# A change to a kernel

A Trainium2 kernel in raw Bass. Each change is traced through the code before it is run; then its result is given, and at the end why.

## The inputs

From the reference program:

~~~python
D_MODEL = 1024
BATCH = 1
SEQ = 1024
DEPTH = 1
CHUNK = 64
Q_BLOCK = 128
HEAD_DIM = 64
DA_HEADS = 4
DA_VDIM = 2 * HEAD_DIM
DA_QK_WIDTH = DA_HEADS * 2 * HEAD_DIM
DA_WIDTH = DA_HEADS * DA_VDIM
SB_HEADS = 8
SB_WIDTH = SB_HEADS * HEAD_DIM
MIX_WIDTH = DA_WIDTH + SB_WIDTH
IN_WIDTH = 2 * DA_QK_WIDTH + DA_WIDTH + 3 * SB_WIDTH
ROPE_THETA = 500000.0
ROPE_DIM = HEAD_DIM // 4
PEER_HEADS = 8
PEER_QDIM = 256
PEER_HALF = PEER_QDIM // 2
N_KEYS = 128
N_EXPERTS = N_KEYS * N_KEYS
PEER_TOPK = 16
PEER_TOKEN_BLOCK = 128
EPS = 1e-6
kernel_name = "hybrid_diffattn_stickbreaking_peer"
_drawn_inputs = setup_inputs
def setup_inputs(seed: int = 0) -> dict:
    key = jax.random.key(seed)
    ks = jax.random.split(key, 12)
    f32 = jnp.float32
    nrm = lambda k, shp, sc: jax.random.normal(k, shp, f32) * sc
    return {
        "x": nrm(ks[0], (BATCH, SEQ, D_MODEL), 1.0),
        "norm1_g": 1.0 + nrm(ks[1], (DEPTH, D_MODEL), 0.02),
        "w_in": nrm(ks[2], (DEPTH, D_MODEL, IN_WIDTH), D_MODEL ** -0.5),
        "da_qk_norm_g": 1.0 + nrm(ks[3], (DEPTH, 2, HEAD_DIM), 0.02),
        "da_lambda": nrm(ks[4], (DEPTH, 4, HEAD_DIM), 0.1),
        "da_subln_g": 1.0 + nrm(ks[5], (DEPTH, DA_VDIM), 0.02),
        "w_out": nrm(ks[6], (DEPTH, MIX_WIDTH, D_MODEL), MIX_WIDTH ** -0.5),
        "norm2_g": 1.0 + nrm(ks[7], (DEPTH, D_MODEL), 0.02),
        "peer_wq": nrm(ks[8], (DEPTH, D_MODEL, PEER_HEADS * PEER_QDIM), D_MODEL ** -0.5),
        "peer_keys": nrm(ks[9], (DEPTH, PEER_HEADS, 2, N_KEYS, PEER_HALF), PEER_HALF ** -0.5),
        "peer_u": nrm(ks[10], (DEPTH, N_EXPERTS, D_MODEL), D_MODEL ** -0.5),
        "peer_v": nrm(ks[11], (DEPTH, N_EXPERTS, D_MODEL), PEER_HEADS ** -0.5),
    }
def setup_inputs(seed=0):
    import zlib
    import numpy as np
    out = dict(_drawn_inputs(seed))
    spreads = {}
    factors = {'da_lambda': 126.824, 'da_subln_g': 2.898, 'norm2_g': 4.259}
    for name, (base, spread) in spreads.items():
        noise = np.random.default_rng([zlib.crc32(name.encode()), seed]).standard_normal(out[name].shape)
        drawn = base * np.exp(spread * noise) if base else spread * noise
        out[name] = __import__('jax').numpy.asarray(drawn.astype(out[name].dtype))
    for name, factor in factors.items():
        out[name] = (out[name] * factor).astype(out[name].dtype)
    return out
~~~

## The kernel

This version passes the check below. Parts that the changes do not touch are left out, as marked.

~~~python
import concourse.bass as bass
from concourse import mybir
from contextlib import ExitStack
F = mybir.dt.float32
R = mybir.dt.float32r
U32 = mybir.dt.uint32
ACT = mybir.ActivationFunctionType
ALU = mybir.AluOpType
AX = mybir.AxisListType
P = 128
T = 1024
D = 1024
C = D // P
TB = T // P
HALF = 512
PEER_HEADS = 8
K = 16
NK = 128
PICKS = PEER_HEADS * K
GB = 2
TD = T - GB * P
LOW = -3.0e38
EPS = 1e-6
def project(nc, a_hi, a_lo, ident, cos_d, sin_d, x_d, norm_g_d, w_d, qk_g_d, q_hi_d, q_lo_d, k_hi_d, k_lo_d,
            v_d, mask_raw, mask, unit, lam, sub_g, mask_da_d, mask_sb_d, lam_d, sub_g_d, first_pair, pair_in):
    G = 6
    ITEMS = 8
    HD = 64
    NH = HALF // HD
    ROT = HD // 4 // 2
    with ExitStack() as c:
        def sb(name, shape, dt=F):
            return c.enter_context(nc.sbuf_tensor(name, shape, dt))
        def sem(name):
            return c.enter_context(nc.semaphore(name))
        qk = sb("qk", [P, 2, TB, HALF])
        w_raw = sb("w_raw", [P, C, HALF])
        w_hi = sb("w_hi", [P, 2, C, HALF], R)
        w_lo = sb("w_lo", [P, 2, C, HALF], R)
        x = qk[:, 1].rearrange("p (r h) n -> p r (h n)", h=2)
        gain = sb("gain", [P, D])
        qk_gain = sb("qk_gain", [P, 2, HD])
        cos = sb("cos", [P, TB, ROT])
        sin = sb("sin", [P, TB, ROT])
        spare = sb("spare", [P, 4, TB // 2 * NH * ROT])
        sq = sb("sq", [P, 2, HALF])
        st = gain.rearrange("p (s n) -> p s n", s=2)
        st_hi = sb("st_hi", [P, 2, HALF], R)
        st_lo = sb("st_lo", [P, 2, HALF], R)
        ss = sb("ss", [P, TB])
        rstd = sb("rstd", [P, TB])
        qk_ss = sb("qk_ss", [P, 2, TB, NH])
        qk_rstd = sb("qk_rstd", [P, 2, TB, NH])
        neg_half = sb("neg_half", [P, TB * NH])
        tr_ps = c.enter_context(nc.psum_tensor("tr_ps", [P, 2, C, P], F))
        pr_ps = c.enter_context(nc.psum_tensor("pr_ps", [P, 4, HALF], F))
        x_in = [sem(f"x_in{n}") for n in range(4)]
        small_in = sem("small_in1")
        later_in = sem("later_in1")
        w_in = sem("w_in")
        const_ok = sem("const_ok")
        ss_ok = sem("ss_ok")
        var_ok = sem("x_var_ok")
        rstd_ok = sem("x_rstd_ok")
        xs_ok = sem("xs_ok")
        tr_ok = sem("tr_ok")
        hi_ok = sem("a_hi_ok1")
        lo_ok = sem("a_lo_ok1")
        w_hi_ok = sem("w_hi_ok")
        w_lo_ok = sem("w_lo_ok")
        pr_ok = sem("pr_ok")
        copied = sem("copied")
        sq_ok = sem("qk_sq_ok")
        qss_ok = sem("qss_ok")
        qvar_ok = sem("qvar_ok")
        qrstd_ok = sem("qrstd_ok")
        scaled = sem("scaled")
        gained = sem("gained")
        rot_mul = sem("rot_mul")
        rot_ok = sem("rot_ok")
        qt_ok = sem("qt_ok")
        st_ok = sem("st_ok")
        st_lo_ok = sem("st_lo_ok")
# ... lines 84 to 97 stand in the diff
                if tb >= 4:
                    sp.wait_ge(tr_ok, tb - 3)
                sp.dma_start(x[:, tb % 4], x_d[tb * P:(tb + 1) * P, :]).then_inc(x_in[tb % 4], 16)
            def load_w(g):
                if g:
                    sp.wait_ge(w_lo_ok, 4 * g)
                sp.dma_start(w_raw[:, :, :], w_d[:, g * HALF:(g + 1) * HALF]
                             .rearrange("(c p) n -> p c n", p=P)).then_inc(w_in, 16)
            def store(n):
                what, k = stores[n]
                m = kind_index(n)
                sp.wait_ge(st_ok, n + 1)
                if what[0] == "v":
                    cols = slice(0, HALF) if what == "va" else slice(HALF, D)
                    sp.dma_start(v_d[k * P:(k + 1) * P, cols], st[:, m % 2]).then_inc(v_out[m % 2], 16)
                    return
                cols = slice((k % 2) * HALF, (k % 2) * HALF + HALF)
                pair = k // 2 + (4 if what[1] == "b" else 0)
                hi_d, lo_d = (q_hi_d, q_lo_d) if what[0] == "q" else (k_hi_d, k_lo_d)
                sp.dma_start(hi_d[pair][:, cols], st_hi[:, m % 2].bitcast(F)).then_inc(qk_out[m % 2], 16)
                sp.wait_ge(st_lo_ok, m + 1)
                sp.dma_start(lo_d[pair][:, cols], st_lo[:, m % 2].bitcast(F)).then_inc(qk_out[m % 2], 16)
            load_x(0)
            sp.dma_start(gain[:, :], norm_g_d.unsqueeze(0).to_broadcast([P, D])).then_inc(small_in, 16)
            sp.dma_start(qk_gain[:, :, :], qk_g_d.unsqueeze(0).to_broadcast([P, 2, HD])).then_inc(small_in, 16)
            sp.dma_start(cos[:, :, :], cos_d.rearrange("(b p) r -> p b r", p=P)).then_inc(small_in, 16)
            sp.dma_start(sin[:, :, :], sin_d.rearrange("(b p) r -> p b r", p=P)).then_inc(small_in, 16)
            for tb in range(1, 4):
                load_x(tb)
            load_w(0)
            for tb in range(4, TB):
                load_x(tb)
            sp.dma_start(mask_raw[:, 0], mask_da_d).then_inc(later_in, 16)
            sp.dma_start(mask_raw[:, 1], mask_sb_d).then_inc(later_in, 16)
            sp.dma_start(lam[:, :, :], lam_d.unsqueeze(0).to_broadcast([P, 4, HD])).then_inc(later_in, 16)
            sp.dma_start(sub_g[:, :], sub_g_d.unsqueeze(0).to_broadcast([P, P])).then_inc(later_in, 16)
# ... lines 134 to 147 stand in the diff
                sp.wait_ge(v_out[n], 16 * ITEMS)
                sp.wait_ge(qk_out[n], 32 * 2 * ITEMS)
        @block.gpsimd
        def _(pool):
            pool.memset(neg_half[:, :], -0.5).then_inc(const_ok, 1)
            pool.wait_ge(const_ok, 1)
            def split_low(g, part):
                s = slice(2 * part, 2 * part + 2)
                pool.wait_ge(w_hi_ok, 4 * g + part + 1)
                pool.tensor_tensor(w_lo[:, g % 2, s], w_raw[:, s], w_hi[:, g % 2, s].bitcast(F),
                                   ALU.subtract).then_inc(w_lo_ok, 1)
            for tb in range(TB):
# ... lines 160 to 167 stand in the diff
                        split_low(g + 1, part)
                if g < 2:
                    pool.wait_ge(qvar_ok, g + 1)
                    pool.tensor_tensor(qk_rstd[:, g].rearrange("p b h -> p (b h)"),
                                       qk_ss[:, g].rearrange("p b h -> p (b h)"), neg_half[:, :],
                                       ALU.pow).then_inc(qrstd_ok, 1)
        @block.scalar
        def _(act):
            def split_high(g, part):
                s = slice(2 * part, 2 * part + 2)
                act.wait_ge(w_in, 16 * (g + 1))
                if g >= 2:
                    act.wait_ge(pr_ok, ITEMS * (g - 1))
                act.activation(w_hi[:, g % 2, s], w_raw[:, s], ACT.Copy).then_inc(w_hi_ok, 1)
            def take_block(tb):
                act.wait_ge(tr_ok, tb + 1)
                act.activation(a_hi[:, :, tb * P:(tb + 1) * P], tr_ps[:, tb % 2], ACT.Copy).then_inc(hi_ok, 1)
            def out_slot(n):
                m = kind_index(n)
                is_v = stores[n][0][0] == "v"
                if m >= 2:
                    act.wait_ge((v_out if is_v else qk_out)[m % 2], (16 if is_v else 32) * (m // 2))
                return (st if is_v else st_hi)[:, m % 2]
            for tb in range(TB + 1):
                if tb < TB:
                    act.wait_ge(x_in[tb % 4], 16 * (tb // 4 + 1))
                    if tb:
                        act.wait_ge(ss_ok, tb)
                    act.activation(spare[:, :, :].rearrange("p a b -> p (a b)"), x[:, tb % 4], ACT.Square,
# ... lines 197 to 204 stand in the diff
                    n = ITEMS * g + k
                    if g < 2:
                        act.wait_ge(pr_ok, n + 1)
                        act.activation(qk[:, g, k], pr_ps[:, n % 4], ACT.Copy)
                        if n >= 2:
                            act.wait_ge(qss_ok, n - 1)
                        act.activation(sq[:, n % 2], pr_ps[:, n % 4], ACT.Square).then_inc(copied, 1)
                    else:
                        slot = out_slot(stored)
                        act.wait_ge(pr_ok, n + 1)
                        act.activation(slot, pr_ps[:, n % 4], ACT.Copy,
                                       scale=HD ** -0.5 if g == 3 else 1.0).then_inc(st_ok, 1)
# ... lines 217 to 229 stand in the diff
            def low(tb):
                dve.wait_ge(hi_ok, tb + 1)
                s = slice(tb * P, (tb + 1) * P)
                dve.tensor_tensor(a_lo[:, :, s], tr_ps[:, tb % 2], a_hi[:, :, s].bitcast(F),
                                  ALU.subtract).then_inc(lo_ok, 1)
            def mean_square(tb):
                dve.wait_ge(ss_ok, tb + 1)
                dve.tensor_scalar(ss[:, tb:tb + 1], ss[:, tb:tb + 1], 1.0 / D, EPS, ALU.mult,
                                  ALU.add).then_inc(var_ok, 1)
            dve.wait_ge(small_in, 64)
            mean_square(0)
            for tb in range(TB + 1):
                if tb < TB:
                    dve.wait_ge(rstd_ok, tb + 1)
                    dve.scalar_tensor_tensor(out=x[:, tb % 4], in0=x[:, tb % 4], scalar=rstd[:, tb:tb + 1],
                                             in1=gain[:, :], op0=ALU.mult, op1=ALU.mult).then_inc(xs_ok, 1)
                if tb + 1 < TB:
                    mean_square(tb + 1)
                if tb >= 1:
                    low(tb - 1)
            heads = "p b (h d) -> p b h d"
            def store_low(n):
                what, k = stores[n]
                m = kind_index(n)
                if what[1] == "a":
                    src = tr_ps[:, k // 2 % 2, 4 * (k % 2):4 * (k % 2) + 4].rearrange("p a b -> p (a b)")
                else:
                    src = pr_ps[:, k % 4]
                dve.wait_ge(st_ok, n + 1)
# ... lines 259 to 267 stand in the diff
                    dve.wait_ge(copied, n + 1)
                    dve.tensor_reduce(qk_ss[:, g, k], sq[:, n % 2].rearrange("p (h d) -> p h d", d=HD), AX.X,
# ... lines 270 to 277 stand in the diff
                                  .to_broadcast([P, TB * NH, HD]), ALU.mult).then_inc(scaled, 1)
                dve.wait_ge(scaled, g + 1)
                dve.tensor_tensor(flat, flat, qk_gain[:, g].unsqueeze(1).to_broadcast([P, TB * NH, HD]),
                                  ALU.mult).then_inc(gained, 1)
                dve.wait_ge(gained, g + 1)
                for part in range(2):
                    m = 2 * g + part
                    bs = slice(4 * part, 4 * part + 4)
                    q = qk[:, g, bs].rearrange(heads, d=HD)
                    q1, q2 = q[:, :, :, 0:ROT], q[:, :, :, ROT:2 * ROT]
                    co = cos[:, bs].unsqueeze(2).to_broadcast([P, 4, NH, ROT])
                    si = sin[:, bs].unsqueeze(2).to_broadcast([P, 4, NH, ROT])
                    t = [spare[:, n].rearrange("p (b h r) -> p b h r", b=4, h=NH) for n in range(4)]
                    if m:
                        dve.wait_ge(rot_ok, m)
                    dve.tensor_tensor(t[0], q1, co, ALU.mult)
                    dve.tensor_tensor(t[1], q2, si, ALU.mult)
                    dve.tensor_tensor(t[2], q2, co, ALU.mult)
                    dve.tensor_tensor(t[3], q1, si, ALU.mult).then_inc(rot_mul, 1)
# ... lines 297 to 311 stand in the diff
                for ch in range(C):
                    last = pe.transpose(tr_ps[:, tb % 2, ch], x[:, tb % 4, ch * P:(ch + 1) * P], ident[:, :])
                last.then_inc(tr_ok, 1)
            def item(g, k):
                n = ITEMS * g + k
                if 4 <= n < 4 + 2 * ITEMS:
                    pe.wait_ge(copied, n - 3)
# ... lines 319 to 325 stand in the diff
                    cols = slice(k // 2 * P, k // 2 * P + P)
                    passes = [(w[:, s, ch, cols], a[:, ch, wide]) for ch in range(C)
                              for w, a in ((w_hi, a_hi), (w_hi, a_lo), (w_lo, a_hi))]
                else:
                    rows = slice(k * P, (k + 1) * P)
                    passes = [(a[:, ch, rows], w[:, s, ch]) for ch in range(C)
                              for a, w in ((a_hi, w_hi), (a_lo, w_hi), (a_hi, w_lo))]
# ... lines 333 to 354 stand in the diff
        with ExitStack() as first:
            def sb(name, shape, dt=F):
                return first.enter_context(nc.sbuf_tensor(name, shape, dt))
            self.gain = sb("gain3", [P, D])
            self.w_raw = sb("w_raw3", [P, C, HALF])
            self.xs = sb("xs", [P, 2, D])
            self.keysT = sb("keysT", [P, 2 * PEER_HEADS, NK])
            self.w_hi = sb("w_hi3", [P, 2, C, HALF], R)
            self.w_lo = sb("w_lo3", [P, 2, C, HALF], R)
            self.h = sb("h", [P, TB, D])
            self.key_top = self.h[:, 0].rearrange("p (b n k) -> p b n k", b=4, k=K)
            self.key_ix = self.h[:, 1].bitcast(U32).rearrange("p (b n k) -> p b n k", b=4, k=K)
        def sb(name, shape, dt=F):
            return c.enter_context(nc.sbuf_tensor(name, shape, dt))
        self.u_raw = sb("u_raw", [P, C, P])
        self.u_hi, self.u_lo = [], []
        for n in range(2):
            self.u_hi.append(sb(f"u_hi{n}", [P, C, P], R))
            self.u_lo.append(sb(f"u_lo{n}", [P, C, P], R))
        self.row_hot = sb("row_hot", [P, 2, 8, NK])
        self.col_gate = sb("col_gate", [P, 2, 8, NK])
        self.hid = sb("hid", [P, 2, TD])
        self.best = sb("best", [P, PEER_HEADS, K])
        self.pick = sb("pick", [P, PEER_HEADS, K], U32)
        self.share = sb("share", [P, PEER_HEADS, K])
        self.col_t = sb("col_t", [P, P])
        self.score = sb("score", [P, 2 * PEER_HEADS, NK])
        self.found = sb("found", [P, GB, D])
        self.stage = sb("stage", [P, 2, NK, 64])
        self.top = sb("top", [P, PEER_HEADS, 2, K])
        self.top_ix = sb("top_ix", [P, PEER_HEADS, 2, K], U32)
        self.top_ixf = sb("top_ixf", [P, PEER_HEADS, 2, K])
        self.pick_part = sb("pick_part", [P, 2, PEER_HEADS, K], U32)
        self.expert = sb("expert", [P, 2, PEER_HEADS, K])
        self.row_t = sb("row_t", [P, P])
        self.g_t = sb("g_t", [P, P])
        self.pick_u = sb("pick_u", [P, GB, PICKS], U32)
        self.pick_share = sb("pick_share", [P, GB, PICKS])
        self.u_in = sem("u_in")
        self.u_hi_ok = sem("u_hi_ok")
        self.u_lo_ok = sem("u_lo_ok")
        self.q_ok = sem("q_ok")
        self.top_ok = sem("top_ok3")
        self.sc_out = sem("sc_out")
def route(nc, block, sem, m, a_hi, a_lo, x_first, ident, x_d, w_out_d, norm_g_d, wq_d, keysT_d, h_d, uT_d, score_d):
    G = 6
    ITEMS = 8
    KEYS = 2 * PEER_HEADS
    with ExitStack() as c:
        def sb(name, shape, dt=F):
            return c.enter_context(nc.sbuf_tensor(name, shape, dt))
        w_raw, w_hi, w_lo, h, xs, gain, keysT = m.w_raw, m.w_hi, m.w_lo, m.h, m.xs, m.gain, m.keysT
        qT = xs[:, 0].rearrange("p (s n) -> p s n", s=2)
        rest = xs[:, 1, 0:HALF].rearrange("p (b n) -> p b n", b=4)
        sc = xs[:, 1, HALF:D].rearrange("p (b n) -> p b n", b=4)
        top, top_ix = m.key_top, m.key_ix
        tick = sb("tick3", [P, 4])
        ss = sb("ss3", [P, TB])
        rstd = sb("rstd3", [P, TB])
        neg_half = sb("neg_half3", [P, 1])
        pr_ps = m.banks[:, 0:4]
        tr_ps = m.banks[:, 4:6].rearrange("p b (c n) -> p (b c) n", c=C // 2)
        sc_ps = m.banks[:, 6:8].rearrange("p s (b n) -> p s b n", b=4)
        x_in = sem("x_in3")
        small_in = sem("small_in3")
        first_in = [sem(f"first_in3{n}") for n in range(4)]
        first_hi = sem("first_hi3")
        first_lo = [sem(f"first_lo3{n}") for n in range(4)]
        w_in = sem("w_in3")
        w_hi_ok = sem("w_hi_ok3")
        w_lo_ok = sem("w_lo_ok3")
        u_in, u_hi_ok, u_lo_ok = m.u_in, m.u_hi_ok, m.u_lo_ok
        const_ok = sem("const_ok3")
        pr_ok = sem("pr_ok3")
        added = sem("h_added")
        h_out = sem("h_out")
        ss_ok = sem("ss_ok3")
        var_ok = sem("var_ok3")
        rstd_ok = sem("rstd_ok3")
        xs_ok = sem("xs_ok3")
        tr_ok = sem("tr_ok3")
        hi_ok = sem("hi_ok3")
        lo_ok = sem("lo_ok3")
# ... lines 438 to 445 left out
        SCORED = 4 * ITEMS
        @block.sync
        def _(sp):
            def load_w(g):
# ... lines 450 to 453 left out
                else:
                    sp.wait_ge(w_lo_ok, 4 * (g - 1))
                sp.dma_start(w_raw[:, :, :], src.rearrange("(c p) n -> p c n", p=P)).then_inc(w_in, 16)
            def load_u(j):
                sp.dma_start(m.u_raw[:, :, :], uT_d[j]).then_inc(u_in, 16)
            for part in range(4):
                s = slice(2 * part, 2 * part + 2)
                sp.dma_start(w_raw[:, s], w_out_d[2 * part * P:(2 * part + 2) * P, 0:HALF]
# ... lines 462 to 471 left out
            for n in range(SCORED):
                if n == ITEMS:
                    load_w(4)
                if n == 2 * ITEMS:
                    load_w(5)
                if n == 3 * ITEMS:
# ... lines 478 to 488 left out
        def _(pool):
            pool.memset(neg_half[:, :], -0.5).then_inc(const_ok, 1)
            pool.wait_ge(const_ok, 1)
            def split_low(g):
                for part in range(4):
                    s = slice(2 * part, 2 * part + 2)
                    pool.wait_ge(w_hi_ok, g)
                    pool.tensor_tensor(w_lo[:, g % 2, s], w_raw[:, s], w_hi[:, g % 2, s].bitcast(F),
                                       ALU.subtract).then_inc(w_lo_ok, 1)
            for part in (0, 2):
                s = slice(2 * part, 2 * part + 2)
                pool.wait_ge(first_hi, part + 1)
                pool.tensor_tensor(w_lo[:, 0, s], w_raw[:, s], w_hi[:, 0, s].bitcast(F),
                                   ALU.subtract).then_inc(first_lo[part], 1)
            split_low(1)
            for tb in range(TB):
# ... lines 505 to 507 left out
                if tb == 2:
                    split_low(2)
            for g in range(3, G):
                split_low(g)
            pool.wait_ge(u_hi_ok, 1)
            pool.tensor_tensor(m.u_lo[0][:, :, :], m.u_raw[:, :, :], m.u_hi[0][:, :, :].bitcast(F), ALU.subtract).then_inc(u_lo_ok, 1)
        @block.scalar
        def _(act):
            def split_high(g):
                act.wait_ge(w_in, 16 * g)
                if g >= 2:
                    act.wait_ge(pr_ok, ITEMS * (g - 1))
                act.activation(w_hi[:, g % 2], w_raw[:, :, :], ACT.Copy).then_inc(w_hi_ok, 1)
# ... lines 521 to 526 left out
            def take_block(tb):
                act.wait_ge(tr_ok, tb + 1)
                act.activation(a_hi[:, :, tb * P:(tb + 1) * P], tr_ps[:, :, :], ACT.Copy).then_inc(hi_ok, 1)
            for part in range(4):
                s = slice(2 * part, 2 * part + 2)
                act.wait_ge(first_in[part], 16)
                act.activation(w_hi[:, 0, s], w_raw[:, s], ACT.Copy).then_inc(first_hi, 1)
            split_high(1)
            for tb in range(TB + 2):
                if tb < TB:
                    squares(tb)
                if tb == 1:
                    split_high(2)
                if tb >= 2:
                    take_block(tb - 2)
            for n in range(SCORED):
                act.wait_ge(pr_ok, 2 * ITEMS + n + 1)
# ... lines 544 to 546 left out
                if n % ITEMS == 1 and n // ITEMS < 3:
                    split_high(3 + n // ITEMS)
                if n == SCORED - 4:
                    act.wait_ge(u_in, 16)
                    act.wait_ge(w_lo_ok, 4 * (G - 1))
                    act.activation(m.u_hi[0][:, :, :], m.u_raw[:, :, :], ACT.Copy).then_inc(u_hi_ok, 1)
        @block.vector
        def _(dve):
            def add(g, tb):
                n = ITEMS * g + tb
# ... lines 557 to 563 left out
            def scale(tb):
# ... lines 565 to 568 left out
            def low(tb):
                dve.wait_ge(hi_ok, tb + 1)
                s = slice(tb * P, (tb + 1) * P)
                dve.tensor_tensor(a_lo[:, :, s], tr_ps[:, :, :], a_hi[:, :, s].bitcast(F),
                                  ALU.subtract).then_inc(lo_ok, 1)
            for part in (1, 3):
                s = slice(2 * part, 2 * part + 2)
                dve.wait_ge(first_hi, part + 1)
                dve.tensor_tensor(w_lo[:, 0, s], w_raw[:, s], w_hi[:, 0, s].bitcast(F),
                                  ALU.subtract).then_inc(first_lo[part], 1)
# ... lines 579 to 582 left out
            for tb in range(TB + 2):
                if tb < TB:
                    add(1, tb)
                if 1 <= tb <= TB:
                    mean(tb - 1)
                    scale(tb - 1)
# ... lines 589 to 624 left out
        def _(pe):
            def out_item(g, tb):
                n = ITEMS * g + tb
# ... lines 628 to 630 left out
                passes = [(a[:, ch, rows], w[:, g % 2, ch]) for ch in range(C)
                          for a, w in ((a_hi, w_hi), (a_lo, w_hi), (a_hi, w_lo))]
# ... lines 633 to 637 left out
            def turn(tb):
                pe.wait_ge(xs_ok, tb + 1)
                if tb >= 1:
                    pe.wait_ge(lo_ok, tb)
                for ch in range(C):
                    src = x_first[:, tb] if tb < GB else xs[:, tb % 2]
                    last = pe.transpose(tr_ps[:, ch], src[:, ch * P:(ch + 1) * P], ident[:, :])
                last.then_inc(tr_ok, 1)
            def query_item(n):
                g, k = 2 + n // ITEMS, n % ITEMS
# ... lines 648 to 651 left out
                passes = [(w[:, g % 2, ch, cols], a[:, ch, wide]) for ch in range(C)
                          for w, a in ((w_hi, a_hi), (w_hi, a_lo), (w_lo, a_hi))]
# ... lines 654 to 664 left out
            for g in range(2):
                if g:
                    pe.wait_ge(w_lo_ok, 4)
# ... lines 668 to 673 left out
            pe.wait_ge(lo_ok, TB)
            for n in range(SCORED + 1):
                if n < SCORED:
                    if n % ITEMS == 0:
                        pe.wait_ge(w_lo_ok, 4 * (2 + n // ITEMS))
# ... lines 679 to 681 left out
def hidden(nc, block, sem, m, x_hi, x_lo, x_first, iota, iota16, ident, uT_d, u_d, score_d, hid_d, gate_d,
# ... lines 683 to 695 left out
    with ExitStack() as c:
        def sb(name, shape, dt=F):
            return c.enter_context(nc.sbuf_tensor(name, shape, dt))
# ... lines 699 to 742 left out
        def _(sp):
# ... lines 744 to 755 left out
            def body(tb, phase, ahead, last):
                for s in range(SLOTS):
# ... lines 758 to 771 left out
                    elif s < PARTS and phase > GB:
# ... lines 773 to 785 left out
        def _(act):
# ... lines 787 to 789 left out
            def round_u(j, s, first):
                act.wait_ge(u_in, 16 * (j + 1))
                if not first:
                    act.wait_ge(hid_mm, j - 1)
                act.activation(u_hi[s][:, :, :], u_raw[:, :, :], ACT.Copy).then_inc(u_hi_ok, 1)
            def scale_columns(j, s):
                act.wait_ge(hot_ok, j - NO_GATES + 1)
                for i in range(TOK):
                    t = s * TOK + i
                    last = act.activation(col_gate[:, s % 2, i], col_gate[:, s % 2, i], ACT.Copy,
                                          scale=g_t[:, t:t + 1])
# ... lines 801 to 835 left out
        def _(pool):
            def low_u(j, s):
                pool.wait_ge(u_hi_ok, j + 1)
                pool.tensor_tensor(u_lo[s % 2][:, :, :], u_raw[:, :, :], u_hi[s % 2][:, :, :].bitcast(F),
                                   ALU.subtract).then_inc(u_lo_ok, 1)
# ... lines 841 to 871 left out
        def _(dve):
# ... lines 873 to 945 left out
            def pairs_second(tb):
# ... lines 947 to 951 left out
                dve.tensor_tensor(share[:, :, :], best[:, :, :],
                                  best[:, :, 0:1].to_broadcast([P, H, K]), ALU.subtract).then_inc(ranked, 1)
# ... lines 954 to 988 left out
            def read_tables(tb, first):
                dve.wait_ge(turned, tb - GB + 1)
                if not first:
# ... lines 992 to 1058 left out
            def body(tb, phase, last):
# ... lines 1060 to 1077 left out
                elif not last:
# ... lines 1079 to 1094 left out
        def _(pe):
            def turn(tb):
                pe.wait_ge(looked, LOOKS * (tb + 1))
                for n, src in enumerate((expert[:, 0], expert[:, 1], share[:, :, :])):
                    last = pe.transpose(turn_ps[:, n], src.rearrange("p h k -> p (h k)"), ident[:, :])
# ... lines 1100 to 1133 left out
def load_pair(sp, n, buffers, q_hi_d, q_lo_d, k_hi_d, k_lo_d, loaded):
    HD = 64
    q_both, k_hi, k_lo = buffers
    for part in range(2):
        rows = slice(part * HD, part * HD + HD)
        for half, q_d in enumerate((q_hi_d, q_lo_d)):
            here = slice(half * HD, half * HD + HD)
            sp.dma_start(q_both[here, part].bitcast(F), q_d[n][rows]).then_inc(loaded, 16)
            sp.dma_start(k_hi[here, part].bitcast(F), k_hi_d[n][rows]).then_inc(loaded, 16)
            sp.dma_start(k_lo[here, part].bitcast(F), k_lo_d[n][rows]).then_inc(loaded, 16)
def attend(nc, ident, mask, unit, lam, sub_g, mix_hi, mix_lo, q_hi_d, q_lo_d, k_hi_d, k_lo_d,
           v_d, first_pair, pair_in):
    HEADS_A = 4
    HEADS_B = 8
    HD = 64
# ... lines 1149 to 1161 left out
    with ExitStack() as c:
        def sb(name, shape, dt=F):
            return c.enter_context(nc.sbuf_tensor(name, shape, dt))
        def sem(name):
            return c.enter_context(nc.semaphore(name))
# ... lines 1167 to 1185 left out
        lam_prod = sb("lam_prod", [P, 2, HD])
# ... lines 1187 to 1189 left out
        s_ps = c.enter_context(nc.psum_tensor("s_ps", [P, 2, T], F))
        wT_ps = c.enter_context(nc.psum_tensor("wT_ps", [P, 2, PER, P], F))
        o_ps = c.enter_context(nc.psum_tensor("o_ps", [P, HALF], F))
        oT_ps = c.enter_context(nc.psum_tensor("oT_ps", [P, HALF], F))
# ... lines 1194 to 1214 left out
        lo_ok = sem("lo_ok")
# ... lines 1216 to 1265 left out
        def _(act):
# ... lines 1267 to 1302 left out
            def breaks(n):
# ... lines 1304 to 1308 left out
                act.activation(soft[:, n % 2, w], z_ps(n)[:, w], ACT.Sigmoid, scale=-1.0).then_inc(left_ok, 1)
# ... lines 1310 to 1323 left out
            def mix_high_b(k):
                h, half = k // 2, k % 2
                rows = slice((h % 2) * HD, (h % 2) * HD + HD)
# ... lines 1327 to 1337 left out
        def _(dve):
# ... lines 1339 to 1383 left out
            def mix_low(h, half):
                s = slice(half * HALF, (half + 1) * HALF)
                dve.wait_ge(hi_ok, 2 * h + half + 1)
                dve.tensor_tensor(mix_lo[:, h, s], oT_ps[:, :], mix_hi[:, h, s].bitcast(F),
                                  ALU.subtract).then_inc(lo_ok, 1)
# ... lines 1389 to 1394 left out
            dve.tensor_tensor(neg_lam[:, :], lam_exp[:, 1:2], lam_exp[:, 0:1], ALU.subtract).then_inc(lam_ok, 1)
# ... lines 1396 to 1431 left out
            def mix_low_b(k):
                h, half = k // 2, k % 2
                rows = slice((h % 2) * HD, (h % 2) * HD + HD)
                s = slice(half * HALF, (half + 1) * HALF)
                dve.wait_ge(hib_ok, k + 1)
                dve.tensor_tensor(mix_lo[rows, 4 + h // 2, s], o_half(k)[rows, :],
                                  mix_hi[rows, 4 + h // 2, s].bitcast(F), ALU.subtract).then_inc(lob_ok, 1)
# ... lines 1439 to 1444 left out
        def _(pe):
# ... lines 1446 to 1466 left out
            def turn(us, u, w, taken, done):
                h, i = us[u]
                for n, blocks in enumerate(pieces(i)):
# ... lines 1470 to 1472 left out
                    for k, b in enumerate(blocks):
                        last = pe.transpose(wT_ps[:, at % 2, k], w[:, b * P:(b + 1) * P], ident[:, :])
# ... lines 1475 to 1486 left out
            def turn_head(h, half):
                pe.wait_ge(on_ok, 2 * h + 2)
                if h or half:
                    pe.wait_ge(lo_ok, 2 * h + half)
                for k in range(4):
                    last = pe.transpose(oT_ps[:, k * P:(k + 1) * P], o[:, h % 2, 4 * half + k], ident[:, :])
# ... lines 1493 to 1508 left out
            def scores_b(n):
                h, i = units_b[n]
                pair = HEADS_A + h // 2
                if i == 0 and h % 2 == 0:
                    pe.wait_ge(qk_in[pair % 2], LOADED * (pair // 2 + 1))
                if h or i >= 4:
                    pe.wait_ge(take_ok, n - z_before(i) + 1)
                scores(z_ps(n), 2 * (pair % 2) + h % 2, i, 1).then_inc(z_ok, 1)
# ... lines 1517 to 1530 left out
            pe.wait_ge(lo_ok, 2 * HEADS_A)
# ... lines 1532 to 1543 left out
def weigh(nc, v_d, hid_d, gate_d, h_d, pick_v, pick_act, out_d):
# ... lines 1545 to 1553 left out
    with ExitStack() as c:
        def sb(name, shape, dt=F):
            return c.enter_context(nc.sbuf_tensor(name, shape, dt))
        def sem(name):
            return c.enter_context(nc.semaphore(name))
# ... lines 1559 to 1567 left out
        part = c.enter_context(nc.psum_tensor("part", [P, BANKS, D], F))
        first_sum = c.enter_context(nc.psum_tensor("first_sum", [P, GB, D], F))
# ... lines 1570 to 1633 left out
        def _(act):
            def high(g, s, first):
                for x in range(HALVES):
                    act.wait_ge(v_in, 16 * (HALVES * g + x + 1))
                    if not first:
# ... lines 1639 to 1648 left out
        def _(pool):
            def gather(k):
                for b in range(GB):
                    if k >= PICK:
                        pool.wait_ge(picked[b], k - PICK + 1)
                    elif k == PICK - 1:
# ... lines 1655 to 1658 left out
            for g in range(GROUPS):
                s = g % 2
                for x in range(HALVES):
                    q = HALVES * g + x
                    pool.wait_ge(v_hi_ok, q + 1)
                    pool.tensor_tensor(v_lo[:, s, half(x)], v_raw[:, :, :], v_hi[:, s, half(x)].bitcast(F),
                                       ALU.subtract).then_inc(v_lo_ok, 1)
# ... lines 1666 to 1668 left out
                    pool.tensor_tensor(a_lo[:, s, half(x)], act_in[:, x], a_hi[:, s, half(x)].bitcast(F),
                                       ALU.subtract).then_inc(a_lo_ok, 1)
# ... lines 1671 to 1673 left out
        def _(dve):
# ... lines 1675 to 1692 left out
            def group(g, left):
# ... lines 1694 to 1714 left out
            group(0, 2)
            group(1, 2)
            with dve.Fori(1, TURNS - 1) as p:
                group(2 * p, 2)
                group(2 * p + 1, 2)
            group(GROUPS - 2, 1)
            group(GROUPS - 1, 0)
# ... lines 1722 to 1725 left out
        def _(pe):
            def group(g, s, first):
                for n in range(DENSE):
                    if not (first and n < BANKS):
# ... lines 1730 to 1741 left out
            group(0, 0, True)
            group(1, 1, False)
            with pe.Fori(1, TURNS) as p:
                group(2 * p, 0, False)
                group(2 * p + 1, 1, False)
# ... lines 1747 to 1755 left out
def layer(nc, x, norm1_g, w_in, qk_norm_g, lam, subln_g, w_out, norm2_g, wq, keysT, uT, u, v, ident_d, iota_d,
          mask_da_d, mask_sb_d, cos_d, sin_d, out):
    def dram(name, shape):
        return nc.dram_tensor(name, shape, F, kind="Internal").ap()
# ... lines 1760 to 1768 left out
    with ExitStack() as outer:
        pick_v = outer.enter_context(nc.sbuf_tensor("pick_v", [P, GB, PICKS], U32))
        pick_act = outer.enter_context(nc.sbuf_tensor("pick_act", [P, GB, PICKS], F))
        with ExitStack() as c:
            def sb(name, shape, dt=F):
                return c.enter_context(nc.sbuf_tensor(name, shape, dt))
            side_hi = sb("side_hi", [P, C, T], R)
            side_lo = sb("side_lo", [P, C, T], R)
            ident = sb("ident", [P, P])
            iota = sb("iota", [P, NK])
            load_constants(nc, [(ident, ident_d), (iota, iota_d)])
            with ExitStack() as near:
                def small(name, shape, dt=F):
                    return near.enter_context(nc.sbuf_tensor(name, shape, dt))
# ... lines 1783 to 1788 left out
                with ExitStack() as pair:
                    first_pair = tuple(pair.enter_context(nc.sbuf_tensor(name, [P, 2, T], R))
                                       for name in ("q_both0", "k_hi0", "k_lo0"))
                project(nc, side_hi, side_lo, ident, cos_d, sin_d, x, norm1_g, w_in, qk_norm_g, q_hi_d, q_lo_d,
                        k_hi_d, k_lo_d, val_d, mask_raw, mask, unit, lam_all, sub_g, mask_da_d, mask_sb_d, lam,
                        subln_g, first_pair, pair_in)
                attend(nc, ident, mask, unit, lam_all, sub_g, side_hi, side_lo, q_hi_d, q_lo_d,
                       k_hi_d, k_lo_d, val_d, first_pair, pair_in)
            x_first = sb("x_first", [P, GB, D])
            def sem(name):
                return c.enter_context(nc.semaphore(name))
            m = Shared(nc, c, sem)
            with nc.Block() as block:
                route(nc, block, sem, m, side_hi, side_lo, x_first, ident, x, w_out, norm2_g, wq, keysT, h_d, uT,
                      score_d)
                hidden(nc, block, sem, m, side_hi, side_lo, x_first, iota, iota[:, 0:K], ident, uT, u, score_d, hid_d,
                       gate_d, pick_v, pick_act)
        weigh(nc, v, hid_d, gate_d, h_d, pick_v, pick_act, out)
def kernel(x, norm1_g, w_in, da_qk_norm_g, da_lambda, da_subln_g, w_out, norm2_g, peer_wq, peer_keys,
# ... lines 1808 to 1817 left out
    arrays = {
# ... lines 1819 to 1831 left out
        "ident": np.eye(P, dtype=np.float32),
# ... lines 1833 to 1844 left out
    out = nc.dram_tensor("out_0", (T, D), F, kind="ExternalOutput").ap()
# ... lines 1846 to 1848 left out
~~~

## The check

Each version is built for the chip and then run in the instruction-level simulator with its race detector on. The run must end, and the outputs must be finite and agree with the reference within bounds. A version can fail by a data race, a semaphore race, a deadlock, NaN or inf, wrong values, a read of memory that it has not written, or a refusal by the build. The simulator fills memory that was never written with NaN and refuses most reads of bytes that still belong to an earlier tile.

## Change 1, to the kernel above

~~~diff
--- before.py
+++ after.py
@@ -84,14 +84,16 @@
         v_out = [sem("v_out0"), sem("v_out1")]
         qk_out = [sem("qk_out0"), sem("qk_out1")]
         block = c.enter_context(nc.Block())
-        stores = ([("qa", k) for k in range(ITEMS)] + [("va", k) for k in range(ITEMS)]
-                  + [("ka", k) for k in range(ITEMS)] + [("qb", k) for k in range(ITEMS)]
-                  + [("kb", k) for k in range(ITEMS)] + [("vb", k) for k in range(ITEMS)])
+        stores = [(what, 2 * pair + half) for group in (("va", "qa"), ("qb", "ka")) for pair in range(4)
+                  for what in group for half in range(2)]
+        stores += [(what, k) for what in ("kb", "vb") for k in range(ITEMS)]
         def stores_until(n):
             g, k = n // ITEMS, n % ITEMS
             return stores.index(({2: "va", 3: "qb", 4: "kb", 5: "vb"}[g], k)) + 1
         def kind_index(n):
             return sum((w[0] == "v") == (stores[n][0][0] == "v") for w, _ in stores[:n])
+        def lows_until(what, k):
+            return kind_index(stores.index((what, k))) + 1
         @block.sync
         def _(sp):
             def load_x(tb):
@@ -134,14 +136,14 @@
             for g in range(1, 4):
                 load_w(g)
             for n in range(len(stores)):
-                if n == 2 * ITEMS:
+                if n == ITEMS + 4:
                     load_w(4)
-                if n == 3 * ITEMS + 5:
+                if n == 3 * ITEMS + 4:
                     load_w(5)
                 if n == 4 * ITEMS:
                     sp.wait_ge(qt_ok, 8)
                     for slot in range(2):
-                        sp.wait_ge(qk_out[slot], 32 * 5)
+                        sp.wait_ge(qk_out[slot], 32 * (lows_until("ka", 1) // 2))
                     load_pair(sp, 0, first_pair, q_hi_d, q_lo_d, k_hi_d, k_lo_d, pair_in)
                 store(n)
             for n in range(2):
@@ -160,8 +162,8 @@
                 pool.wait_ge(var_ok, tb + 1)
                 pool.tensor_tensor(rstd[:, tb:tb + 1], ss[:, tb:tb + 1], neg_half[:, 0:1],
                                    ALU.pow).then_inc(rstd_ok, 1)
-                if tb >= 4:
-                    split_low(0, tb - 4)
+                if 3 <= tb < 7:
+                    split_low(0, tb - 3)
             for g in range(G):
                 if g + 1 < G:
                     for part in range(4):
@@ -197,8 +199,8 @@
                                    accum_out=ss[:, tb:tb + 1]).then_inc(ss_ok, 1)
                 if tb >= 1:
                     take_block(tb - 1)
-                if 4 <= tb < TB:
-                    split_high(0, tb - 4)
+                if 3 <= tb < 7:
+                    split_high(0, tb - 3)
             stored = 0
             for g in range(G):
                 for k in range(ITEMS):
@@ -217,13 +219,13 @@
                         stored += 1
                     if 1 <= k < 5 and g + 1 < G:
                         split_high(g + 1, k - 1)
-                if g in (1, 2):
-                    for pair in range(4):
+                    if g in (2, 3) and k % 2:
+                        pair = k // 2
                         for half in range(2):
                             slot = out_slot(stored)
-                            act.wait_ge(qt_ok, 4 * (g - 1) + pair + 1)
+                            act.wait_ge(qt_ok, 4 * (g - 2) + pair + 1)
                             act.activation(slot, tr_ps[:, pair % 2, 4 * half:4 * half + 4], ACT.Copy,
-                                           scale=HD ** -0.5 if g == 1 else 1.0).then_inc(st_ok, 1)
+                                           scale=HD ** -0.5 if g == 2 else 1.0).then_inc(st_ok, 1)
                             stored += 1
         @block.vector
         def _(dve):
@@ -259,9 +261,10 @@
                 dve.scalar_tensor_tensor(out=st_lo[:, m % 2], in0=src, scalar=HD ** -0.5 if what[0] == "q" else 1.0,
                                          in1=st_hi[:, m % 2].bitcast(F), op0=ALU.mult,
                                          op1=ALU.subtract).then_inc(st_lo_ok, 1)
-            def store_lows(what):
-                for k in range(ITEMS):
-                    store_low(stores.index((what, k)))
+            def store_lows(first, last):
+                for n in range(first, last):
+                    if stores[n][0][0] != "v":
+                        store_low(n)
             for g in range(2):
                 for k in range(ITEMS):
                     n = ITEMS * g + k
@@ -270,8 +273,6 @@
                                       ALU.add).then_inc(qss_ok, 1)
                 dve.wait_ge(qss_ok, ITEMS * (g + 1))
                 dve.tensor_scalar(qk_ss[:, g], qk_ss[:, g], 1.0 / HD, EPS, ALU.mult, ALU.add).then_inc(qvar_ok, 1)
-                if g == 1:
-                    store_lows("qa")
                 dve.wait_ge(qrstd_ok, g + 1)
                 flat = qk[:, g].rearrange("p b (h d) -> p (b h) d", d=HD)
                 dve.tensor_tensor(flat, flat, qk_rstd[:, g].rearrange("p b h -> p (b h)").unsqueeze(2)
@@ -297,15 +298,14 @@
                     dve.wait_ge(rot_mul, m + 1)
                     dve.tensor_tensor(q1, t[0], t[1], ALU.subtract)
                     dve.tensor_tensor(q2, t[2], t[3], ALU.add).then_inc(rot_ok, 1)
-            store_lows("ka")
+            store_lows(0, 2 * ITEMS)
             dve.wait_ge(later_in, 64)
             dve.tensor_copy(unit[:, :], ident[:, :])
             dve.tensor_copy(mask[:, :, :], mask_raw[:, :, :])
-            for what in ("qb", "kb"):
-                store_lows(what)
+            store_lows(2 * ITEMS, len(stores))
         @block.tensor
         def _(pe):
-            for tb in range(TB):
+            def turn_x(tb):
                 pe.wait_ge(xs_ok, tb + 1)
                 if tb >= 2:
                     pe.wait_ge(lo_ok, tb - 1)
@@ -319,7 +319,7 @@
                 if n >= 4 + 2 * ITEMS:
                     pe.wait_ge(st_ok, stores_until(n - 4))
                     if (n - 4) // ITEMS in (3, 4):
-                        pe.wait_ge(st_lo_ok, n - 4 - ITEMS + 1)
+                        pe.wait_ge(st_lo_ok, lows_until("qb" if (n - 4) // ITEMS == 3 else "kb", (n - 4) % ITEMS))
                 s = g % 2
                 if g in (3, 4):
                     wide = slice((k % 2) * HALF, (k % 2) * HALF + HALF)
@@ -331,24 +331,34 @@
                     passes = [(a[:, ch, rows], w[:, s, ch]) for ch in range(C)
                               for a, w in ((a_hi, w_hi), (a_lo, w_hi), (a_hi, w_lo))]
                 for m, (l, r) in enumerate(passes):
+                    if n == 0 and m % 6 == 0:
+                        pe.wait_ge(w_lo_ok, m // 6 + 1)
                     last = pe.matmul(pr_ps[:, n % 4], l, r, start=m == 0, stop=m == len(passes) - 1)
                 last.then_inc(pr_ok, 1)
+            def turn_heads(which, pair):
+                pe.wait_ge(rot_ok, 2 * which + 2)
+                if pair >= 2:
+                    pe.wait_ge(st_lo_ok, lows_until("ka" if which else "qa", 2 * (pair - 2) + 1))
+                elif which:
+                    pe.wait_ge(st_lo_ok, lows_until("qa", 2 * (pair + 2) + 1))
+                for tb in range(TB):
+                    last = pe.transpose(tr_ps[:, pair % 2, tb],
+                                        qk[:, which, tb, pair * P:(pair + 1) * P], ident[:, :])
+                last.then_inc(qt_ok, 1)
+            for tb in range(TB):
+                turn_x(tb)
+                if tb >= 4:
+                    pe.wait_ge(lo_ok, tb - 3)
+                    item(0, tb - 4)
             for g in range(G):
-                pe.wait_ge(w_lo_ok, 4 * (g + 1))
-                for k in range(ITEMS):
+                if g:
+                    pe.wait_ge(w_lo_ok, 4 * (g + 1))
+                for k in range(4 if g == 0 else 0, ITEMS):
                     if g == 0:
                         pe.wait_ge(lo_ok, k + 1)
                     item(g, k)
-                if g in (1, 2):
-                    pe.wait_ge(rot_ok, 2 * g)
-                    for pair in range(4):
-                        n = 4 * (g - 1) + pair
-                        if pair >= 2 or g == 2:
-                            pe.wait_ge(st_lo_ok, ITEMS * (g - 1) + 2 * (pair - 1))
-                        for tb in range(TB):
-                            last = pe.transpose(tr_ps[:, pair % 2, tb],
-                                                qk[:, g - 1, tb, pair * P:(pair + 1) * P], ident[:, :])
-                        last.then_inc(qt_ok, 1)
+                    if g in (2, 3) and k % 2:
+                        turn_heads(g - 2, k // 2)
 class Shared:
     def __init__(self, nc, c, sem):
         self.banks = c.enter_context(nc.psum_tensor("banks", [P, 8, HALF], F))
~~~

### Trace

1. The diff in order.
 - `stores` becomes va/qa by pairs (n 0..15), qb/ka by pairs (16..31), kb (32..39), vb (40..47). `lows_until` is new.
 - SP: `load_w(4)` goes before store 12, `load_w(5)` before store 28. The `qk_out` threshold before `load_pair` changes.
 - Pool: `split_low(0, part)` runs at tb 3..6 instead of 4..7.
 - Act: `split_high(0, part)` runs at tb 3..6. The head copies from `tr_ps` move inside the k loop of g = 2, 3.
 - DVE: the `store_low` calls are regrouped into stores 0..15 and 16..47.
 - PE: `turn_x` is a function. `item(0, tb-4)` is interleaved with it. `item` gains `w_lo_ok` waits for n = 0. `turn_heads` runs inside g = 2, 3.

2. Order of `stores` against Act. For g = 2, Act writes va0, va1, then at k = 1 qa0, qa1, then va2, and so on. That is n = 0, 1, 2, 3, 4. For g = 3 it is qb0, qb1, ka0, ka1 = 16..19. The counter `stored` and the list agree. The scale `HD ** -0.5 if g == 2` falls on qa, and the item path scales at g == 3, which is qb.

3. Does the `load_pair` threshold cover pair 0? `kind_index` for qk counts qa as 0..7, then qb0 8, qb1 9, ka0 10, ka1 11. So `lows_until("ka", 1)` is 12, and each slot must reach 32 * 6 = 192. Each store adds 32 to its slot, so m = 0..11 must have landed, which holds qa0, qa1, ka0, ka1. Within a slot a store does not overlap the next, because `out_slot` waits for `32 * (m // 2)` before it is rewritten. `load_pair` writes memory allocated and released before `project`, so it can lie over project's buffers. `qt_ok` 8 means all eight `turn_heads` have finished reading `qk`. Closed.

4. Reuse of `tr_ps` by `turn_heads`. Pairs 0 and 1 with which = 0 follow `lo_ok` 8 (from `item(0, 7)`), so the x blocks are taken. Pair 2 waits `lows_until("qa", 1)` = 2, and pair 3 waits 4. With which = 1, pairs 0 and 1 wait 6 and 8, the lows of qa5 and qa7. Pairs 2 and 3 wait 12 and 16, the lows of ka1 and ka3. Each low waits `st_ok`, so Act's read is over too. Closed by `pe.wait_ge(st_lo_ok, lows_until(...))`.

5. Reuse of `pr_ps` in the later items. n = 20 waits `stores_until(16)` = 1 (va0). n = 28 waits for qb0: `st_ok` 17 and `st_lo_ok` 9. n = 32 waits for qb4: 25 and 17. n = 36 waits for kb0: 33 and 25. All match the list from step 1.

6. Weight loads on SP. `load_w(4)` before store 12 waits `w_lo_ok` 16, hence `split_high(3, 3)`. Act issues that after va4 (n = 8), so no store from 12 on is needed first. `load_w(5)` before store 28 waits 20, hence `split_high(4, 3)` after qb4 (n = 24). Both are reachable.

7. The early phase: does `item(0, 0)` have its weights when the PE reaches it? The PE runs:
 `turn_x(tb)` / `if tb >= 4:` / `pe.wait_ge(lo_ok, tb - 3)` / `item(0, tb - 4)`.
 So its order is `turn_x(0)` to `turn_x(4)`, then `item(0, 0)`, then `turn_x(5)`. After `turn_x(4)`, `tr_ok` stands at 5.
 Inside `item(0, 0)` there are 8 * 3 = 24 passes, and `if n == 0 and m % 6 == 0` waits `w_lo_ok` 1, 2, 3, 4 at m = 0, 6, 12, 18. All four parts of group 0 are therefore needed before `turn_x(5)` is issued. The Trainium skill's tensor engine page has matmuls start and complete in program order, with only weight loads pulled ahead, so a later transpose does not pass a waiting matmul.

8. Who makes the fourth increment? `split_low(0, 3)` on Pool, at tb = 6, waits `w_hi_ok` `4 * 0 + 3 + 1` = 4. The fourth `w_hi_ok` is Act's `split_high(0, 3)`, at tb = 6 of its loop. Act's order within one tb is Square of x[tb], `take_block(tb - 1)`, then `split_high(0, tb - 3)`.
 - tb = 3: `take_block(2)` needs `tr_ok` 3; then part 0.
 - tb = 4: `take_block(3)` needs 4; then part 1.
 - tb = 5: `take_block(4)` needs 5; then part 2.
 - tb = 6: `take_block(5)` runs `act.wait_ge(tr_ok, tb + 1)`, that is 6; only then part 3.
 `tr_ok` 6 comes from `turn_x(5)`, which stands behind `item(0, 0)` on the PE.

9. Can anything else break this circle? Within `project`, the lines that move `tr_ok` are `last.then_inc(tr_ok, 1)` in `turn_x`, one per block. `w_hi_ok` is moved only by `split_high`, and group 0's parts come only from this loop. `w_in` 16 for group 0 is long met by `load_w(0)`. Act's queue is strictly in order, so `split_high(0, 3)` cannot pass `take_block(5)`. The Square of x[6] is not the obstacle: `load_x(6)` needs only `tr_ok` 3.
 With three parts available, the PE gets through m = 0..17 and stops at m = 18 on `w_lo_ok` 4. Act stops on `tr_ok` 6. Pool stops on `w_hi_ok` 4. The cycle is PE → Pool → Act → PE.

10. Would the earlier placement have had it? There all `turn_x` blocks preceded any item, so `tr_ok` reached 8 without any weights. The interleaving creates the dependence, and moving the splits one trip earlier is not enough: part 3 would need to lie before `take_block(5)`.

11. Weighing. The later reordering (steps 2 to 6) closes on its waits. The early phase contains a circular wait that no timing avoids: `item(0, 0)` needs part 3 of w_lo, part 3 stands behind `take_block(5)`, and that needs `turn_x(5)`, queued behind `item(0, 0)`. No race or bad value was found ahead of it, so the forecast is that the run stops in `project` with PE, Act and Pool waiting on one another.

Verdict before the run: it deadlocks (chance of passing: 3 in 100).

### Result

The version deadlocked.

~~~text
DeadlockException: Deadlock detected!
simulate(): machine quiescent with 43 timeline(s) still parked — deadlock:
  core 0 I-305: parked on SemWait { wait: SyncWait { sync_type: semaphore, id: 117, ant_name: Some("w_hi_ok"), wait_mode: sem_ge_imm, wait_value: Some(4), wait_reg: None }, receive_overhead_ns: 35 }
  core 0 I-391: parked on SemWait { wait: SyncWait { sync_type: semaphore, id: 114, ant_name: Some("tr_ok"), wait_mode: sem_ge_imm, wait_value: Some(6), wait_reg: None }, receive_overhead_ns: 8 }
[cut]
~~~

## Trying a fix

Steps 7 to 9 found this circle: I-305 is Pool's `split_low(0, 3)` on `w_hi_ok` 4, I-391 is Act's `take_block(5)` on `tr_ok` 6; the rest of the message is cut. Act must issue part 3 before that block; swapping the two statements suffices.

~~~diff
--- before.py
+++ after.py
@@ -198,8 +198,8 @@
                     act.activation(spare[:, :, :].rearrange("p a b -> p (a b)"), x[:, tb % 4], ACT.Square,
                                    accum_out=ss[:, tb:tb + 1]).then_inc(ss_ok, 1)
+                if 3 <= tb < 7:
+                    split_high(0, tb - 3)
                 if tb >= 1:
                     take_block(tb - 1)
-                if 3 <= tb < 7:
-                    split_high(0, tb - 3)
             stored = 0
             for g in range(G):
~~~

At tb = 6 part 3 now needs only `w_in` 16 and the Square of x[6], which follows `take_block(4)` and `tr_ok` 5. Pool's `var_ok` 7 needs that Square too, not `turn_x(5)`. So `w_lo_ok` reaches 4 and the PE goes on. Buffers and counts stay as they were. What remains is a fault in the reordered stores that the deadlock hid, some of whose waits are left out; their printed counts agree. Chance of passing: 88 in 100.

The patched version passed the check.

The run confirms the circle: one swap of statements on Act ends it. It is a cure; the PE's interleaving and all its waits remain. The reordered stores passed too, on the simulator and not on a chip. The try called some of their waits left out; all of those waits are printed, in `project` above and in the diff of change 1. The swap gives up an order: each of blocks 2 to 5 is now taken behind one more weight part, block 2 thus behind `w_in` 16, although only part 3 needed it. Starting `item(0, 0)` after `turn_x(5)` would also mend it.

## Why change 1 failed

The deciding rule is in the code: each engine's printed order and its counts. The Trainium skill's tensor engine page has strict FIFO for ScalarE, and program order for matmuls, which rule out an escape, so a chip would hang too. Before the change, the PE issued every x transpose ahead of any item, so on the PE no wait for weights stood in front of a block that Act still had to take.

The trace in hindsight. The forecast was right, and steps 7 to 9 decided it. The last clause of step 10 gives the place of the repair: part 3 before `take_block(5)`.

Recounting steps 3 to 6 gives the same thresholds: 192 per slot, `st_lo_ok` 9, 17 and 25, `w_lo_ok` 16 and 20. One clause of step 10 is false: in the kernel above, `tr_ok` did not reach 8 without any weights. The PE's last x block there waits `xs_ok` 8, hence `rstd_ok` 8, and Pool raises that only after `split_low(0, 2)`, which needs `w_in` 16 and Act's first three parts. No split of group 0 there waited for an item, so there was still no circle and the step's conclusion holds.

To carry over. When work is interleaved into an engine's producer loop, take the last value the new work waits for on each semaphore and trace it back through every engine's program order. Check that no link needs a later instruction of that same engine.
